# A change to a kernel

A Trainium2 kernel in Tile for eight cores. Each change is traced through the code before it is run; then its result is given, and at the end why.

## The inputs

From the reference program:

~~~python
D_MODEL = 1024
BATCH = 1
SEQ = 256
DEPTH = 1
MEM_LEN = 256
W_A = D_MODEL
A_CONV = 3
W_B = D_MODEL
B_CONV = 31
X_HEADS = 4
X_HEAD_DIM = D_MODEL // X_HEADS
W_X = X_HEADS * X_HEAD_DIM
N_BRANCH = 3
N_IN = 3 * W_A + 2 * W_B + W_X + N_BRANCH * D_MODEL
SPLITS = [W_A, 2 * W_A, 3 * W_A, 3 * W_A + 2 * W_B, 3 * W_A + 2 * W_B + W_X]
N_GROUPS = 4
EXPERTS_PER_GROUP = 8
N_EXPERTS = N_GROUPS * EXPERTS_PER_GROUP
TOP_K_IN_GROUP = 2
D_FF_EXPERT = D_MODEL // 2
EPS = 1e-6
kernel_name = "hybrid_gated_conv_xattn_hmoe"
_drawn_inputs = setup_float32
def setup_float32(seed: int = 0) -> dict:
    key = jax.random.key(0)
    ks = jax.random.split(key, 26)
    f32 = jnp.float32
    nrm = lambda k, shape, scale: jax.random.normal(k, shape, f32) * scale
    L, D = DEPTH, D_MODEL
    return {
        "x": nrm(ks[0], (BATCH, SEQ, D), 1.0),
        "mem": nrm(ks[1], (BATCH, MEM_LEN, D), 1.0),
        "mix_norm_g": 1.0 + nrm(ks[2], (L, D), 0.02),
        "mem_norm_g": 1.0 + nrm(ks[3], (L, D), 0.02),
        "w_in": nrm(ks[4], (L, D, N_IN), D ** -0.5),
        "b_gate": nrm(ks[5], (L, N_BRANCH * D), 0.02),
        "conv_a_w": nrm(ks[6], (L, A_CONV, W_A), A_CONV ** -0.5),
        "w_out_a": nrm(ks[7], (L, W_A, D), W_A ** -0.5),
        "b_glu": nrm(ks[8], (L, 2 * W_B), 0.02),
        "conv_b_w": nrm(ks[9], (L, B_CONV, W_B), B_CONV ** -0.5),
        "conv_b_b": nrm(ks[10], (L, W_B), 0.02),
        "ln_b_g": 1.0 + nrm(ks[11], (L, W_B), 0.02),
        "ln_b_b": nrm(ks[12], (L, W_B), 0.02),
        "w_out_b": nrm(ks[13], (L, W_B, D), W_B ** -0.5),
        "b_out_b": nrm(ks[14], (L, D), 0.02),
        "w_kv": nrm(ks[15], (L, D, 2 * W_X), D ** -0.5),
        "w_out_x": nrm(ks[16], (L, W_X, D), W_X ** -0.5),
        "w_o": nrm(ks[17], (L, D, D), D ** -0.5),
        "ffn_norm_g": 1.0 + nrm(ks[18], (L, D), 0.02),
        "w_group": nrm(ks[19], (L, D, N_GROUPS), D ** -0.5),
        "b_group": nrm(ks[20], (L, N_GROUPS), 0.01),
        "w_router": nrm(ks[21], (L, D, N_EXPERTS), D ** -0.5),
        "b_router": nrm(ks[22], (L, N_EXPERTS), 0.01),
        "w_gate_up": nrm(ks[23], (L, N_EXPERTS, D, 2 * D_FF_EXPERT), D ** -0.5),
        "w_down": nrm(ks[24], (L, N_EXPERTS, D_FF_EXPERT, D), D_FF_EXPERT ** -0.5),
        "final_norm_g": 1.0 + nrm(ks[25], (D,), 0.02),
    }
def setup_float32(seed=0):
    import zlib
    import numpy as np
    out = dict(_drawn_inputs(seed))
    spreads = {}
    factors = {'mem_norm_g': 8.0,
     'b_gate': 5.542,
     'b_glu': 2.888,
     'conv_b_b': 2.955,
     'ln_b_g': 28.153,
     'ln_b_b': 24.594,
     'b_out_b': 19.254,
     'b_group': 50.04,
     'b_router': 36.1,
     'final_norm_g': 7.851,
     'ffn_norm_g': 6.869}
    for name, (base, spread) in spreads.items():
        noise = np.random.default_rng([zlib.crc32(name.encode()), seed]).standard_normal(out[name].shape)
        drawn = base * np.exp(spread * noise) if base else spread * noise
        out[name] = jnp.asarray(drawn.astype(out[name].dtype))
    for name, factor in factors.items():
        out[name] = (out[name] * factor).astype(out[name].dtype)
    return out
def setup_inputs():
    return {k: jnp.asarray(v).astype(jnp.bfloat16) for k, v in setup_float32(0).items()}
~~~

## The kernel

This version passes the check below. Lines that stand in the diff are not repeated here, as marked.

~~~python
import concourse.bass as bass
from concourse import mybir
from concourse.masks import make_identity, make_upper_triangular
BF = mybir.dt.bfloat16
F16 = mybir.dt.float16
F32 = mybir.dt.float32
ALU = mybir.AluOpType
ACTF = mybir.ActivationFunctionType
AX = mybir.AxisListType
# ... lines 10 to 16 stand in the diff
        "w_gate_up": (None, eight, None, None),
        "w_down": (None, eight, None, None),
        "conv_b_w": (None, None, eight),
        "conv_a_w": (None, None, eight),
        "conv_b_b": (None, eight),
        "ln_b_g": (None, eight),
        "ln_b_b": (None, eight),
        "b_out_b": (None, eight),
        "w_out_a": (None, None, eight),
        "w_out_b": (None, None, eight),
        "w_out_x": (None, None, eight),
        "w_o": (None, None, eight),
        "w_group": (None, eight, None),
        "w_router": (None, eight, None),
    }
def kernel(tc, ins, outs):
    nc = tc.nc
    with (
        tc.sbuf_pool(name="moe", bufs=1) as mp,
        tc.sbuf_pool(name="keep", bufs=1) as kp,
        tc.psum_pool(name="ps", bufs=1) as pp,
    ):
        E = mybir.EngineType
        with tc.manual_schedule(engines={E.PE, E.Activation, E.DVE, E.Pool, E.SP}):
            body(tc, ins, outs, mp, kp, pp)
def body(tc, ins, outs, mp, kp, pp):
    nc = tc.nc
    out = outs[0]
    G = [list(range(8))]
    V, S, P, T, D = nc.vector, nc.scalar, nc.gpsimd, nc.tensor, nc.sync
    cur = []
    nbank = [0]
    def sb(shape, dt, name, tag=None, bufs=None):
        kw = {"bufs": bufs} if bufs else {}
        return cur[-1].tile(shape, dt, name=name, tag=tag or name, **kw)
    def keep(shape, dt, name):
        return kp.tile(shape, dt, name=name)
    def bank(tag="mm", bufs=6, dt=F32):
        nbank[0] += 1
        return pp.tile([128, 512 if dt == F32 else 1024], dt, name=f"b{nbank[0]}", tag=tag, bufs=bufs)
    first = tc.sbuf_pool(name="first", bufs=1)
    cur.append(first.__enter__())
    raw = sb([128, 4, 1024], BF, "raw")
    xt, mt = raw[:, 0:2], raw[:, 2:4]
    xs = ins["x"][0].rearrange("(a p) d -> p a d", p=128)
    ms = ins["mem"][0].rearrange("(a p) d -> p a d", p=128)
    def rows128(nm):
        return ins[nm][0].rearrange("(j p) -> j p", p=128)
    vsA = sb([8, 128], BF, "vsA")
    vsB = sb([55, 128], BF, "vsB")
    vsC = sb([39, 128], BF, "vsC")
    S.dma_start(out=xt[:, 0], in_=xs[:, 0])
    D.dma_start(out=xt[:, 1], in_=xs[:, 1])
    S.dma_start(out=vsA[:], in_=rows128("mix_norm_g"))
    D.dma_start(out=vsB[24:55], in_=ins["conv_b_w"][0])
    S.dma_start(out=vsB[0:16], in_=rows128("b_glu"))
    D.dma_start(out=vsC[12:36], in_=rows128("b_gate"))
    neg = keep([128, 2], F32, "neg")
    P.memset(neg[:], -0.5)
    idb = keep([128, 128], BF, "idb")
    make_identity(nc, idb[:])
    P.dma_start(out=vsB[16:24], in_=rows128("mem_norm_g"))
    P.dma_start(out=vsC[0:8], in_=rows128("ffn_norm_g"))
    for i, nm in enumerate(("conv_b_b", "ln_b_g", "ln_b_b", "b_out_b")):
        P.dma_start(out=vsC[8 + i:9 + i], in_=ins[nm][:, :])
    P.dma_start(out=vsC[36:39], in_=ins["conv_a_w"][0])
    zw = keep([128, 512], BF, "zw")
    V.memset(zw[:], 0.0)
# ... lines 85 to 91 stand in the diff
    paced = []
    def ld(o, i):
        paced.append(D.dma_start(out=o, in_=i))
    def wload(name, src, off, n):
        t = sb([128, 8, n], BF, name)
        ld(t[:], src[:, :, bass.ds(off, n)])
        return t
    def wload0(name):
        t = sb([128, 8, 128], BF, name)
        ld(t[:], ins[name][0].rearrange("(k p) n -> p k n", p=128))
        return t
    c128 = pid * 128
    head = pid // 2
    w_gl = sb([128, 2, 8, 128], BF, "w_gl")
    ld(w_gl[:, 0], wi[:, :, bass.ds(c128 + 4096, 128)])
    ld(w_gl[:, 1], wi[:, :, bass.ds(c128 + 3072, 128)])
    w_gg, w_gv = w_gl[:, 0], w_gl[:, 1]
    ld(mt, ms)
    w_q = wload("w_q", wi, head * 256 + 5120, 256)
    w_k = wload("w_k", wkv, head * 256, 256)
    w_v = wload("w_v", wkv, head * 256 + 1024, 256)
# ... lines 113 to 122 stand in the diff
    wr = sb([128, 36], BF, "wr")
    D.dma_start(out=wr[:, 0:4], in_=ins["w_group"][0])
    D.dma_start(out=wr[:, 4:36], in_=ins["w_router"][0])
    rows = keep([1, 296], BF, "rows")
    P.memset(rows[:, 32:40], 0.0)
    D.dma_start(out=rows[:, 0:4], in_=ins["b_group"][:, :])
    D.dma_start(out=rows[:, 4:36], in_=ins["b_router"][:, :])
    D.dma_start(out=rows[:, 40:168], in_=ins["final_norm_g"][:].unsqueeze(0)[:, bass.ds(c128, 128)])
    D.dma_start(out=rows[:, 168:296], in_=ins["ffn_norm_g"][:, bass.ds(c128, 128)])
    gu, dn = [], []
# ... lines 133 to 147 stand in the diff
    id32 = keep([128, 128], F32, "id32")
    make_identity(nc, id32[:])
    idf = keep([128, 128], F16, "idf")
    make_identity(nc, idf[:])
    def rsq(t):
        P.tensor_tensor(t, t, neg[:], ALU.pow)
    def collective(dsts):
        cm = tc.collective(replica_groups=G, shared_outs=[d[:] for d in dsts], sems=len(dsts))
        return cm, cm.__enter__()
    def bcast(cc, i, src, dst, pat="R p f -> S p R f", **kw):
        cc.wait_later = getattr(cc, "wait_later", [])
        kw = kw or {"repeat": pat}
        inc = cc.remote_dma_broadcast_einops(dst[:], src, remote_sem=cc.sems[i], **kw)
        cc.wait_inc(cc.sems[i], inc, acquire=[dst[:]])
    sta = sb([128, 8, 4], F32, "sta")
    cm1, cc1 = collective([sta])
    def burn(n, src=None):
# ... lines 165 to 178 stand in the diff
        return vt[:, i:i + 1]
    def tr(ps, src, a):
        for j in range(8):
            T.transpose(ps[j % 2][:, (j // 2) * 256 + a * 128:(j // 2) * 256 + a * 128 + 128], src[:, a, j * 128:(j + 1) * 128], idb[:])
    def split(ps, both, j, gc):
        sl = ps[j % 2][:, (j // 2) * 256:(j // 2) * 256 + 256]
        S.activation(both[:, 0, j], sl, ACTF.Copy, scale=col(gc + j))
        V.scalar_tensor_tensor(both[:, 1, j], sl, col(gc + j), both[:, 0, j], ALU.mult, ALU.subtract)
    def dg(eng, k):
        if eng is S:
            S.activation(dgs[:, k], idb[:], ACTF.Copy, scale=hb[:, 1 + k:2 + k])
        else:
            eng.tensor_scalar(dgs[:, k], idb[:], hb[:, 1 + k:2 + k], None, ALU.mult)
# ... lines 192 to 202 stand in the diff
    V.tensor_copy(vt[:, 10:41], vpab[:, 88:119])
    V.tensor_copy(vtr[:, 0:16], vpab[:, 64:80])
# ... lines 205 to 211 stand in the diff
    ps_g, ps_v = bank(), bank()
    rB = sb([128, 256], F32, "rB")
    rp = bank()
    def spread(src, dst):
        for a in range(2):
            T.matmul(dst[:, a * 128:(a + 1) * 128], src[:, a:a + 1].to_broadcast([128, 128]), id32[:], start=True, stop=True)
    for j in range(8):
        split(xps, xT, j, 0)
# ... lines 220 to 228 stand in the diff
    tr(mps, mt, 0)
    tr(mps, mt, 1)
    mT = sb([128, 2, 8, 256], BF, "mT")
    up = sb([128, 286], F32, "up")
    P.memset(up[:, 0:30], 0.0)
    thg = sb([128, 256], F32, "thg")
    vb = sb([128, 256], F32, "vb")
    V.tensor_tensor(thg[:], ps_g[:, 0:256], rB[:], ALU.mult)
    S.activation(thg[:], thg[:], ACTF.Tanh, bias=hb[:, 0:1], scale=0.5)
    V.tensor_tensor(vb[:], ps_v[:, 0:256], rB[:], ALU.mult)
    V.tensor_scalar(vb[:], vb[:], col(8), None, ALU.add)
    V.scalar_tensor_tensor(up[:, 30:286], thg[:], 1.0, vb[:], ALU.add, ALU.mult)
    u2 = sb([128, 2, 286], F16, "u2")
    S.copy(u2[:, 0], up[:])
    V.tensor_tensor(u2[:, 1], up[:], u2[:, 0], ALU.subtract)
    th = (pidt % 2) * 128
    thv = (pidv % 2) * 128
    ps_q = bank()
    def qproj(b):
        for j in range(8):
            for i in range(2):
                T.matmul(ps_q[:, b * 128:b * 128 + 128], w_q[:, j, b * 128:b * 128 + 128], xT[:, i, j, bass.ds(th, 128)], start=(i == 0 and j == 0), stop=(i == 1 and j == 7))
    qproj(0)
    qproj(1)
    for j in range(8):
        split(mps, mT, j, 41)
    ps_c = bank()
# ... lines 256 to 311 stand in the diff
        V.tensor_tensor(k32[:, b], kps[b][:, 0:256], rBm[:], ALU.mult)
# ... lines 313 to 341 stand in the diff
    for h1, h2 in HL:
# ... lines 343 to 359 stand in the diff
    pr = sb([128, 2, 256], F16, "pr")
# ... lines 361 to 385 stand in the diff
            c = (2 * h + m) * 128
            T.transpose(pst[:, c:c + 128], pr[:, h, m * 128:(m + 1) * 128], idf[:])
    pT = sb([128, 2, 2, 128], F16, "pT")
# ... lines 389 to 394 stand in the diff
        n = 0
        for m in range(2):
# ... lines 397 to 423 stand in the diff
        S.activation(t[:], t[:], ACTF.Tanh, bias=half[:, 2 + b:3 + b], scale=0.5)
# ... lines 425 to 438 stand in the diff
        for d in range(4):
            for b in range(2):
                T.matmul(ps_yx[:, 0:256], w_ox[:, 2 * d + b], XAv[:, d, b, h], start=(h == 0 and d == 0 and b == 0), stop=(h == 1 and d == 3 and b == 1))
# ... lines 442 to 456 stand in the diff
    P.memset(ones[:], 1.0)
    ut = keep([128, 128], F16, "ut")
    make_upper_triangular(nc, ut[:], val=1.0, diag=False)
    iot = keep([128, CAP], F32, "iot")
    P.iota(iot[:], pattern=[[1, CAP]], base=1, channel_multiplier=0, allow_small_or_imprecise_dtypes=True)
    rw_ps = bank()
    T.matmul(rw_ps[:, 0:296], onesb[:], rows[:], start=True, stop=True)
    rw = keep([128, 296], F32, "rw")
    S.copy(rw[:], rw_ps[:, 0:296])
    rbias, fg, ng = rw[:, 0:36], rw[:, 40:168], rw[:, 168:296]
    gw = keep([128, 36], F32, "gw")
    V.tensor_scalar(gw[:], wr[:], col(67), None, ALU.mult)
    ps_w = bank()
    for a in range(2):
        T.matmul(ps_w[:, a * 128:(a + 1) * 128], xo[:, a], idb[:], start=(a == 0), stop=False, skip_group_check=True)
    ps_t = bank()
    for a in range(2):
        T.matmul(ps_t[:, a * 128:(a + 1) * 128], idb[:], xo[:, a], start=(a == 0), stop=False, skip_group_check=True)
    burn(5)
    for h in range(2):
        for r in range(8):
            T.matmul(ps_w[:, 0:256], w_o[:, r], M[h][:, r], start=False, stop=(h == 1 and r == 7), skip_group_check=True)
    nT = sb([128, 256], F32, "nT", "nu")
    S.copy(nT[:], ps_w[:, 0:256])
    for a in range(2):
        for r in range(8):
            T.matmul(ps_t[:, a * 128:(a + 1) * 128], M[0][:, r, a * 128:(a + 1) * 128], w_o[:, r], start=False, stop=(a == 1 and r == 7), skip_group_check=True)
# ... lines 484 to 501 stand in the diff
    L = sb([128, 2, 37], F32, "L")
    V.tensor_reduce(L[:], Z1[:].rearrange("p r (a f) -> p a f r", a=2), AX.X, ALU.add)
    rz = sb([128, 2], F32, "rz")
    V.tensor_scalar(rz[:], L[:, :, 36], 1.0 / 1024, EPS, ALU.mult, ALU.add)
    rsq(rz[:])
    lg = sb([128, 2, 36], F32, "lg")
    for a in range(2):
        V.scalar_tensor_tensor(lg[:, a], L[:, a, 0:36], rz[:, a:a + 1], rbias, ALU.mult, ALU.add)
    Zs = sb([128, 2, 8, 128], BF, "Zs")
    for a in range(2):
        S.activation(Zs[:, a], Z[:, :, a * 128:(a + 1) * 128], ACTF.Copy, scale=rz[:, a:a + 1])
    gm = sb([128, 2], F32, "gm")
    V.tensor_reduce(gm[:], lg[:, :, 0:4], AX.X, ALU.max)
    gd = sb([128, 2, 4], F32, "gd")
    V.tensor_tensor(gd[:], lg[:, :, 0:4], gm[:].unsqueeze(2).to_broadcast([128, 2, 4]), ALU.subtract)
    pen = sb([128, 2, 4], F32, "pen")
    V.tensor_scalar(pen[:], gd[:], 0.0, -BIG, ALU.is_lt, ALU.mult)
    em = sb([128, 2, 32], F32, "em")
    V.tensor_tensor(
        em[:].rearrange("p a (g e) -> p a g e", g=4),
        lg[:, :, 4:36].rearrange("p a (g e) -> p a g e", g=4),
        pen[:].unsqueeze(3).to_broadcast([128, 2, 4, 8]), ALU.add)
    top = sb([128, 2, 8], F32, "top")
    for a in range(2):
        V.max(top[:, a], em[:, a])
    mask = sb([128, 2, 32], F16, "mask")
    V.tensor_tensor(mask[:], em[:], top[:, :, 1:2].to_broadcast([128, 2, 32]), ALU.is_ge)
    ps_p = bank()
    T.matmul(ps_p[:, 0:32], ut[:], mask[:, 0], start=True, stop=True)
    T.matmul(ps_p[:, 32:64], ut[:], mask[:, 1], start=True, stop=False)
    T.matmul(ps_p[:, 32:64], ones[:], mask[:, 0], start=False, stop=True)
    wd = sb([128, 2, 32], F32, "wd")
    V.tensor_tensor(wd[:], em[:], top[:, :, 0:1].to_broadcast([128, 2, 32]), ALU.subtract)
    pown = sb([128, 2, 4], F32, "pown")
    po = pidv * 4
    V.scalar_tensor_tensor(pown[:], ps_p[:, 0:64].rearrange("p (a e) -> p a e", a=2)[:, :, bass.ds(po, 4)], 1.0, mask[:, :, bass.ds(po, 4)], ALU.add, ALU.mult)
    sel = sb([128, 2, 4, CAP], BF, "sel")
    iotb = iot[:].unsqueeze(1).to_broadcast([128, 4, CAP])
    for a in range(2):
        V.tensor_tensor(sel[:, a], iotb, pown[:, a].unsqueeze(2).to_broadcast([128, 4, CAP]), ALU.is_equal)
    ge = sb([128, 2, 4], F32, "ge")
    S.activation(ge[:], gd[:], ACTF.Exp)
    we = sb([128, 2, 32], F32, "we")
    S.activation(we[:], wd[:], ACTF.Exp)
    zg = sb([128, 8, 4 * CAP], BF, "zg")
    for r2 in range(4):
        ps = bank()
        for r in range(2):
            for a in range(2):
                T.matmul(ps[:, r * 256:(r + 1) * 256], Zs[:, a, 2 * r2 + r], sel[:, a].rearrange("p e c -> p (e c)"), start=(a == 0), stop=(a == 1))
        (V.tensor_copy if r2 % 2 else S.copy)(zg[:, 2 * r2:2 * r2 + 2].rearrange("p r c -> p (r c)"), ps[:])
    gs = sb([128, 2], F32, "gs")
    V.tensor_reduce(gs[:], ge[:], AX.X, ALU.add)
    V.tensor_tensor(we[:], we[:], mask[:], ALU.mult)
    wsum = sb([128, 2], F32, "wsum")
    V.tensor_reduce(wsum[:], we[:], AX.X, ALU.add)
    V.tensor_tensor(wsum[:], wsum[:], gs[:], ALU.mult)
    V.reciprocal(wsum[:], wsum[:])
    V.tensor_scalar(wsum[:], wsum[:], 0.5, None, ALU.mult)
    comb = sb([128, 2, 4], F32, "comb")
    V.tensor_tensor(comb[:], we[:, :, bass.ds(po, 4)], wsum[:].unsqueeze(2).to_broadcast([128, 2, 4]), ALU.mult)
# ... lines 563 to 572 stand in the diff
        for k in range(8):
            for i in range(2):
                e = 2 * q + i
                T.matmul(ps[i * 64:(i + 1) * 64, :], zg[:, k, e * CAP:(e + 1) * CAP], gu[e][:, k, n * 512:(n + 1) * 512], start=(k == 0), stop=(k == 7))
        return ps
    def act1(q, pg):
        tg = sb([128, 512], F32, f"tg{q}")
        S.activation(tg[:], pg[:], ACTF.Tanh, scale=0.5)
        V.scalar_tensor_tensor(tg[:], tg[:], 1.0, pg[:], ALU.add, ALU.mult)
        return tg
    def act2(q, tg, pu):
        h_ = sb([128, 512], BF, f"h{q}")
        V.tensor_tensor(h_[:], tg[:], pu[:], ALU.mult)
        return h_
    def hT_(q, h_):
        ph = bank("tp", 2, BF)
        for k in range(4):
            T.transpose(ph[:, k * 128:(k + 1) * 128], h_[:, k * 128:(k + 1) * 128], idb[:])
# ... lines 591 to 605 stand in the diff
    pw = bank("tp", 2, BF)
    for a in range(2):
        for s in range(2):
            T.transpose(pw[:, s * 256 + a * 128:s * 256 + a * 128 + 128], selw[:, a].rearrange("p e c -> p (e c)")[:, s * 128:(s + 1) * 128], idb[:])
    S.copy(swT[:].rearrange("p s t -> p (s t)"), pw[:, 0:512])
# ... lines 611 to 644 stand in the diff
    V.tensor_scalar(fs[:], fs[:], 1.0 / 1024, EPS, ALU.mult, ALU.add)
    rsq(fs[:])
    ov = out[0].rearrange("(a p) d -> p a d", p=128)
    ob = [sb([128, 8, 128], BF, f"ob{a}") for a in range(2)]
    S.activation(ob[0][:], F[:, :, 0:128], ACTF.Copy, scale=fs[:, 0:1])
    V.tensor_scalar(ob[1][:], F[:, :, 128:256], fs[:, 1:2], None, ALU.mult)
    D.dma_start(out=ov[:, 1], in_=ob[1][:].rearrange("p r f -> p (r f)"))
    S.dma_start(out=ov[:, 0], in_=ob[0][:].rearrange("p r f -> p (r f)"))
    second.__exit__(None, None, None)
~~~

## The check

Each version is built for the chip and then run in the instruction-level simulator with its race detector on. The run must end, and the outputs must be finite and agree with the reference within bounds. A version can fail by a data race, a semaphore race, a deadlock, NaN or inf, wrong values, a read of memory that it has not written, or a refusal by the build. The simulator fills memory that was never written with NaN and refuses most reads of bytes that still belong to an earlier tile. Tile gives a tile its slot at its first write; tiles of one tag take their slots in the order in which the code first writes them, while other ready work may be reordered; a deadlock over slots is found when the kernel is built.

## Change 1, to the kernel above

~~~diff
--- before.py
+++ after.py
@@ -10,7 +10,7 @@
 EPS = 1e-6
 CAP = 64
 BIG = 1e30
-NT = 20
+NT = 16
 def input_shard_spec():
     eight = ("core_a", "core_b", "hbm")
     return {
@@ -85,7 +85,6 @@
     warm = keep([128, 1], F32, "warm")
     S.activation(warm[:], zw[:, 0:1], ACTF.Tanh)
     pid = D.partition_id()
-    pidt = T.partition_id()
     pidv = V.partition_id()
     wi = ins["w_in"][0].rearrange("(k p) n -> p k n", p=128)
     wkv = ins["w_kv"][0].rearrange("(k p) n -> p k n", p=128)
@@ -113,10 +112,10 @@
     w_av = wload("w_av", wi, c128, 128)
     w_gc = wload("w_gc", wi, c128 + 2048, 128)
     w_gb = wload("w_gb", wi, c128 + 1024, 128)
-    w_g = [wload(f"w_g{b}", wi, c128 + 6144 + 1024 * b, 128) for b in range(3)]
-    w_ob = wload0("w_out_b")
+    w_g = {b: wload(f"w_g{b}", wi, c128 + 6144 + 1024 * b, 128) for b in (2, 0, 1)}
     w_ox = wload0("w_out_x")
     w_oa = wload0("w_out_a")
+    w_ob = wload0("w_out_b")
     w_o = wload0("w_o")
     xo = sb([128, 2, 128], BF, "xo")
     D.dma_start(out=xo[:], in_=xs[:, :, bass.ds(c128, 128)])
@@ -133,15 +132,16 @@
     for e in range(4):
         gu.append(mp.tile([128, 8, 1024], BF, name=f"gu{e}"))
         dn.append(mp.tile([128, 4, 1024], BF, name=f"dn{e}"))
-    for q in range(2):
-        for e in (2 * q, 2 * q + 1):
-            src = ins["w_gate_up"][0, e].rearrange("(k p) n -> p k n", p=128)
-            for i in range(4):
-                ld(gu[e][:, 2 * i:2 * i + 2], src[:, 2 * i:2 * i + 2])
-        for e in (2 * q, 2 * q + 1):
-            src = ins["w_down"][0, e].rearrange("(k p) n -> p k n", p=128)
-            for i in range(2):
-                ld(dn[e][:, 2 * i:2 * i + 2], src[:, 2 * i:2 * i + 2])
+    n1 = len(paced)
+    for e in range(4):
+        src = ins["w_gate_up"][0, e].rearrange("(k p) n -> p k n", p=128)
+        for i in range(4):
+            ld(gu[e][:, 2 * i:2 * i + 2], src[:, 2 * i:2 * i + 2])
+    for e in range(4):
+        src = ins["w_down"][0, e].rearrange("(k p) n -> p k n", p=128)
+        for i in range(2):
+            ld(dn[e][:, 2 * i:2 * i + 2], src[:, 2 * i:2 * i + 2])
+    moe = paced[n1:]
     dep = mybir.DependencyInfo(mybir.DependencyClass.Sync, mybir.DependencyReason.DATA)
     for i in range(3, len(paced)):
         tc.add_manual_dep(paced[i].ins, paced[i - 3].ins.name, dep, reason="pace")
@@ -165,14 +165,15 @@
         ps = bank("tp", 2, BF)[:].bitcast(F32)
         for i in range(n):
             T.matmul(ps[:], zw[:, 0:128], zw[:], start=True, stop=True)
-    burn(5)
+    burn(7)
+    pidt = T.partition_id()
     ss = sb([128, 2], F32, "ss")
     junk = sb([128, 1024], BF, "junk")
     junk2 = sb([128, 1024], BF, "junk2", "mT")
     vt = keep([128, 68], F32, "vt")
     vtr = keep([128, 40], F32, "vtr")
-    vpa = bank()
-    vpab = vpa[:].bitcast(BF)
+    vpa = bank()[:].bitcast(BF)
+    vpab = bank()[:].bitcast(BF)
     hb = keep([128, 32], F32, "hb")
     dgs = sb([128, NT, 128], BF, "dgs")
     def col(i):
@@ -192,11 +193,12 @@
     V.scalar_tensor_tensor(junk2[:], xt[:, 0], 1.0, xt[:, 0], ALU.mult, ALU.mult, accum_out=ss[:, 0:1])
     S.activation(junk[:], xt[:, 1], ACTF.Square, accum_out=ss[:, 1:2])
     xps = [bank("tp", 2, BF) for _ in range(2)]
-    T.transpose(vpab[:, 0:8], vsA[:], idb[0:8, 0:8])
+    T.transpose(vpa[:, 0:8], vsA[:], idb[0:8, 0:8])
     tr(xps, xt, 0)
     tr(xps, xt, 1)
+    burn(2)
     T.transpose(vpab[:, 64:119], vsB[:], idb[0:55, 0:55])
-    V.tensor_copy(vt[:, 0:8], vpab[:, 0:8])
+    V.tensor_copy(vt[:, 0:8], vpa[:, 0:8])
     rs = sb([128, 2], F32, "rs")
     V.tensor_scalar(rs[:], ss[:], 1.0 / 1024, EPS, ALU.mult, ALU.add)
     rsq(rs[:])
@@ -205,7 +207,7 @@
     V.tensor_copy(vt[:, 8:10], vtr[:, 0:16].rearrange("p (s c) -> p s c", c=8)[:, :, bass.ds(pidv, 1)].rearrange("p s c -> p (s c)"))
     V.tensor_scalar(hb[:], vt[:, 9:41], 0.5, None, ALU.mult)
     V.tensor_copy(vt[:, 41:49], vpab[:, 80:88])
-    NP = NT // 2
+    NP = 10
     for k in range(NT - NP, NT):
         dg(P, k)
     xT = sb([128, 2, 8, 256], BF, "xT")
@@ -220,9 +222,10 @@
         for i in range(2):
             for ps, w in ((ps_g, w_gg), (ps_v, w_gv)):
                 T.matmul(ps[:, 0:256], w[:, j, :], xT[:, i, j], start=(i == 0 and j == 0), stop=(i == 1 and j == 7))
-        if j == 5:
+        if j == 2:
             spread(rs, rp)
-    S.copy(rB[:], rp[:, 0:256])
+        if j == 3:
+            S.copy(rB[:], rp[:, 0:256])
     for k in range(NT - NP):
         dg(S if k % 2 else V, k)
     mps = [bank("tp", 2, BF) for _ in range(2)]
@@ -256,56 +259,47 @@
     for i in range(2):
         for k in range(NT):
             T.matmul(ps_c[:, 0:256], dgs[:, k], u2[:, i, k:k + 256], start=(i == 0 and k == 0), stop=(i == 1 and k == NT - 1))
-    vpb = bank()
-    vpbb = vpb[:].bitcast(BF)
+    vpbb = bank()[:].bitcast(BF)
     T.transpose(vpbb[:, 0:39], vsC[:], idb[0:39, 0:39])
-    cv = [sb([128, 256], F32, f"cv{i}") for i in range(2)]
-    for i in range(2):
-        V.tensor_scalar(cv[i][:], up[:, NT + i:NT + i + 256], hb[:, 1 + NT + i:2 + NT + i], None, ALU.mult)
-    for k in range(NT + 2, 31):
-        c_ = cv[(k - NT) % 2]
-        V.scalar_tensor_tensor(c_[:], up[:, k:k + 256], hb[:, 1 + k:2 + k], c_[:], ALU.mult, ALU.add)
-    V.tensor_copy(vt[:, 49:61], vpbb[:, 0:12])
-    V.tensor_tensor(cv[1][:], cv[0][:], cv[1][:], ALU.add)
-    V.scalar_tensor_tensor(cv[0][:], ps_c[:, 0:256], col(57), cv[1][:], ALU.add, ALU.add)
-    ssm = sb([128, 2], F32, "ssm")
-    for a in range(2):
-        S.activation(junk[:], mt[:, a], ACTF.Square, accum_out=ssm[:, a:a + 1])
-    P.tensor_scalar(ssm[:], ssm[:], 1.0 / 1024, EPS, ALU.mult, ALU.add)
-    rsq(ssm[:])
-    def proj(w, rhs, c0=0, ps=None, js=range(8)):
-        ps = ps or bank()
+    def proj(w, rhs, c0=0):
+        ps = bank()
         n = 8 * len(rhs)
-        for j in js:
+        for j in range(8):
             for i, r in enumerate(rhs):
                 k = j * len(rhs) + i
                 T.matmul(ps[:, 0:256], w[:, j, c0:c0 + 128], r[:, j], start=(k == 0), stop=(k == n - 1))
         return ps
     mTs = [mT[:, 0], mT[:, 1]]
     xTs = [xT[:, 0], xT[:, 1]]
-    k0 = proj(w_k, mTs, 0, js=range(4))
-    ps_ct = bank()
-    for a in range(2):
-        T.matmul(ps_ct[:, a * 128:(a + 1) * 128], cv[0][:, a * 128:(a + 1) * 128], id32[:], start=True, stop=True)
-    ct = ps_ct[:, 0:256].rearrange("p (a c) -> p a c", a=2)
-    st = sb([128, 4], F32, "st")
-    V.tensor_reduce(st[:, 0:2], ct, AX.X, ALU.add)
-    for a in range(2):
-        S.activation(junk[:, 0:128], ct[:, a], ACTF.Square, accum_out=st[:, 2 + a:3 + a])
-    bcast(cc1, 0, st[:], sta)
-    cm1.__exit__(None, None, None)
-    proj(w_k, mTs, 0, k0, range(4, 8))
-    rpm = bank()
-    spread(ssm, rpm)
-    kps = [k0, proj(w_k, mTs, 128)]
-    rBm = sb([128, 256], F32, "rBm")
-    S.copy(rBm[:], rpm[:, 0:256])
+    ssm = sb([128, 2], F32, "ssm")
+    for a in range(2):
+        S.activation(junk[:], mt[:, a], ACTF.Square, accum_out=ssm[:, a:a + 1])
+    P.tensor_scalar(ssm[:], ssm[:], 1.0 / 1024, EPS, ALU.mult, ALU.add)
+    rsq(ssm[:])
     q32 = sb([128, 2, 128], F32, "q32")
     qq = sb([128, 2, 2, 128], F16, "qq")
     for b in range(2):
         V.tensor_tensor(q32[:, b], ps_q[:, b * 128:b * 128 + 128], rB[:, bass.ds(thv, 128)], ALU.mult)
     S.copy(qq[:, 0], q32[:])
     V.tensor_tensor(qq[:, 1], q32[:], qq[:, 0], ALU.subtract)
+    cv = [sb([128, 256], F32, f"cv{i}") for i in range(2)]
+    tap_ = [NT]
+    def taps(n):
+        for k in range(tap_[0], min(31, tap_[0] + n)):
+            c_ = cv[(k - NT) % 2]
+            if k < NT + 2:
+                V.tensor_scalar(c_[:], up[:, k:k + 256], hb[:, 1 + k:2 + k], None, ALU.mult)
+            else:
+                V.scalar_tensor_tensor(c_[:], up[:, k:k + 256], hb[:, 1 + k:2 + k], c_[:], ALU.mult, ALU.add)
+            tap_[0] = k + 1
+    taps(7)
+    V.tensor_copy(vt[:, 49:61], vpbb[:, 0:12])
+    kps = [proj(w_k, mTs, 0)]
+    rpm = bank()
+    spread(ssm, rpm)
+    kps.append(proj(w_k, mTs, 128))
+    rBm = sb([128, 256], F32, "rBm")
+    S.copy(rBm[:], rpm[:, 0:256])
     k32 = sb([128, 2, 256], F32, "k32")
     kk = sb([128, 2, 2, 256], F16, "kk")
     for b in range(2):
@@ -313,29 +307,13 @@
         S.copy(kk[:, 0, b], k32[:, b])
     for b in range(2):
         V.tensor_tensor(kk[:, 1, b], k32[:, b], kk[:, 0, b], ALU.subtract)
-    SG = [sb([128, 8, 256], F16, "SGh", "w_gl"), sb([128, 8, 256], F16, "SGl", "w_q")]
-    XA = sb([128, 8, 2, 256], F16, "XA", "raw")
-    XAf = XA[:].rearrange("p r h f -> p r (h f)")
-    A = sb([128, 8, 256], F16, "A", "w_k")
-    cm2, cc2 = collective([SG[0], SG[1], XAf, A])
-    V.tensor_copy(vt[:, 64:67], vpbb[:, 36:39])
-    V.tensor_copy(vtr[:, 0:24], vpbb[:, 12:36])
-    V.tensor_copy(vt[:, 61:64], vtr[:, 0:24].rearrange("p (s c) -> p s c", c=8)[:, :, bass.ds(pidv, 1)].rearrange("p s c -> p (s c)"))
-    V.tensor_copy(vt[:, 67:68], vt[:, 49:57][:, bass.ds(pidv, 1)])
-    half = keep([128, 5], F32, "half")
-    V.tensor_scalar(half[:, 0:2], vt[:, 58:60], 0.5, None, ALU.mult)
-    V.tensor_scalar(half[:, 2:5], vt[:, 61:64], 0.5, None, ALU.mult)
-    sr = sb([128, 4], F32, "sr")
-    V.tensor_reduce(sr[:], sta[:].rearrange("p r f -> p f r"), AX.X, ALU.add)
-    V.tensor_scalar(sr[:], sr[:], 1.0 / 1024, None, ALU.mult)
-    lv = sb([128, 2], F32, "lv")
-    V.tensor_tensor(lv[:], sr[:, 0:2], sr[:, 0:2], ALU.mult)
-    V.tensor_tensor(lv[:], sr[:, 2:4], lv[:], ALU.subtract)
-    V.tensor_scalar(lv[:], lv[:], 0.0, EPS, ALU.max, ALU.add)
-    rsq(lv[:])
-    nu = sb([128, 2, 128], F32, "nu")
-    for a in range(2):
-        V.tensor_scalar(nu[:, a], ct[:, a], sr[:, a:a + 1], lv[:, a:a + 1], ALU.subtract, ALU.mult)
+    def vproj(a):
+        ps = bank()
+        for i in range(2):
+            for j in range(8):
+                T.matmul(ps[:, 0:256], mT[:, i, j, a * 128:(a + 1) * 128], w_v[:, j, :], start=(i == 0 and j == 0), stop=(i == 1 and j == 7))
+        return ps
+    vps = [vproj(0)]
     ps_s = bank()
     HL = ((0, 0), (0, 1), (1, 0))
     n = 0
@@ -343,17 +321,8 @@
         for b in range(2):
             T.matmul(ps_s[:, 0:256], qq[:, h1, b], kk[:, h2, b], start=(n == 0), stop=(n == 5))
             n += 1
-    def vproj(a):
-        ps = bank()
-        for i in range(2):
-            for j in range(8):
-                T.matmul(ps[:, 0:256], mT[:, i, j, a * 128:(a + 1) * 128], w_v[:, j, :], start=(i == 0 and j == 0), stop=(i == 1 and j == 7))
-        return ps
-    vps = [vproj(0)]
-    ps_n = bank()
-    for a in range(2):
-        T.matmul(ps_n[:, a * 128:(a + 1) * 128], nu[:, a], id32[:], start=True, stop=True)
     vps.append(vproj(1))
+    taps(3)
     mx = sb([128, 1], F32, "mx")
     sm = sb([128, 1], F32, "sm")
     pe = sb([128, 256], F32, "pe")
@@ -361,25 +330,30 @@
     V.tensor_reduce(mx[:], ps_s[:, 0:256], AX.X, ALU.max)
     V.tensor_scalar(mx[:], mx[:], -0.0625, None, ALU.mult)
     S.activation(pe[:], ps_s[:, 0:256], ACTF.Exp, bias=mx[:], scale=0.0625, accum_out=sm[:])
-    lth = sb([128, 256], F32, "lth", "thg")
-    S.activation(lth[:], ps_n[:, 0:256], ACTF.Tanh, bias=half[:, 1:2], scale=half[:, 0:1])
-    ls = sb([128, 256], F32, "ls", "vb")
+    taps(2)
     V.reciprocal(sm[:], sm[:])
     V.tensor_scalar(pe[:], pe[:], sm[:], None, ALU.mult)
     S.copy(pr[:, 0], pe[:])
+    taps(1)
     V.tensor_tensor(pr[:, 1], pe[:], pr[:, 0], ALU.subtract)
-    V.tensor_scalar(ls[:], ps_n[:, 0:256], half[:, 0:1], half[:, 1:2], ALU.mult, ALU.add)
-    V.scalar_tensor_tensor(ls[:], lth[:], 1.0, ls[:], ALU.add, ALU.mult)
-    sp = sb([128, 2, 256], F16, "sp")
-    S.copy(sp[:, 0], ls[:])
-    V.tensor_tensor(sp[:, 1], ls[:], sp[:, 0], ALU.subtract)
-    bcast(cc2, 0, sp[:, 0], SG[0])
-    bcast(cc2, 1, sp[:, 1], SG[1])
+    taps(9)
+    V.tensor_tensor(cv[1][:], cv[0][:], cv[1][:], ALU.add)
+    V.scalar_tensor_tensor(cv[0][:], ps_c[:, 0:256], col(57), cv[1][:], ALU.add, ALU.add)
     vv = sb([128, 2, 2, 256], F16, "vv")
     for a in range(2):
         S.activation(vv[:, a, 0], vps[a][:, 0:256], ACTF.Copy, scale=ssm[:, a:a + 1])
         V.scalar_tensor_tensor(vv[:, a, 1], vps[a][:, 0:256], ssm[:, a:a + 1], vv[:, a, 0], ALU.mult, ALU.subtract)
     ps_av = proj(w_av, xTs)
+    ps_ct = bank()
+    for a in range(2):
+        T.matmul(ps_ct[:, a * 128:(a + 1) * 128], cv[0][:, a * 128:(a + 1) * 128], id32[:], start=True, stop=True)
+    ct = ps_ct[:, 0:256].rearrange("p (a c) -> p a c", a=2)
+    st = sb([128, 4], F32, "st")
+    g_st = V.tensor_reduce(st[:, 0:2], ct, AX.X, ALU.add)
+    for a in range(2):
+        S.activation(junk[:, 0:128], ct[:, a], ACTF.Square, accum_out=st[:, 2 + a:3 + a])
+    bcast(cc1, 0, st[:], sta)
+    cm1.__exit__(None, None, None)
     pst = bank("tp", 2, F16)
     for h in range(2):
         for m in range(2):
@@ -389,6 +363,15 @@
     S.copy(pT[:].rearrange("p h m t -> p (h m t)"), pst[:, 0:512])
     rB2 = sb([128, 256], F32, "rB2")
     V.tensor_tensor(rB2[:], rB[:], rB[:], ALU.mult)
+    av = sb([128, 256], F32, "av", "k32")
+    V.tensor_tensor(av[:], ps_av[:, 0:256], rB2[:], ALU.mult)
+    V.tensor_copy(vt[:, 64:67], vpbb[:, 36:39])
+    V.tensor_copy(vtr[:, 0:24], vpbb[:, 12:36])
+    V.tensor_copy(vt[:, 61:64], vtr[:, 0:24].rearrange("p (s c) -> p s c", c=8)[:, :, bass.ds(pidv, 1)].rearrange("p s c -> p (s c)"))
+    V.tensor_copy(vt[:, 67:68], vt[:, 49:57][:, bass.ds(pidv, 1)])
+    half = keep([128, 5], F32, "half")
+    V.tensor_scalar(half[:, 0:2], vt[:, 58:60], 0.5, None, ALU.mult)
+    V.tensor_scalar(half[:, 2:5], vt[:, 61:64], 0.5, None, ALU.mult)
     ps_gc = proj(w_gc, xTs)
     ps_x = bank()
     for b in range(2):
@@ -397,27 +380,56 @@
             for h1, h2 in HL:
                 T.matmul(ps_x[:, b * 128:(b + 1) * 128], vv[:, m, h1, b * 128:(b + 1) * 128], pT[:, h2, m], start=(n == 0), stop=(n == 5))
                 n += 1
-    av = sb([128, 256], F32, "av", "k32")
-    V.tensor_tensor(av[:], ps_av[:, 0:256], rB2[:], ALU.mult)
-    xb = sb([128, 2, 256], F16, "xb")
-    S.copy(xb[:, 0], ps_x[:, 0:256])
-    V.tensor_tensor(xb[:, 1], ps_x[:, 0:256], xb[:, 0], ALU.subtract)
-    bcast(cc2, 2, xb[:].rearrange("p h f -> p (h f)"), XAf)
+    SG = [sb([128, 8, 256], F16, "SGh", "w_gl"), sb([128, 8, 256], F16, "SGl", "w_q")]
+    XA = sb([128, 8, 2, 256], F16, "XA", "raw")
+    XAf = XA[:].rearrange("p r h f -> p r (h f)")
+    A = sb([128, 8, 256], F16, "A", "w_k")
+    M = [sb([128, 8, 256], F16, "Mh", "mT"), sb([128, 8, 256], F16, "Ml", "w_v")]
+    Z1 = keep([128, 8, 74], F32, "Z1")
+    Z = keep([128, 8, 256], BF, "Z")
+    cm2, cc2 = collective([XAf, A, SG[0], SG[1], M[0], M[1], Z1, Z])
     ga = sb([128, 258], F32, "ga")
     P.memset(ga[:, 0:2], 0.0)
     V.tensor_tensor(ga[:, 2:258], ps_gc[:, 0:256], av[:], ALU.mult)
-    ps_gb = proj(w_gb, xTs)
+    xb = sb([128, 2, 256], F16, "xb")
+    S.copy(xb[:, 0], ps_x[:, 0:256])
+    g_xb = V.tensor_tensor(xb[:, 1], ps_x[:, 0:256], xb[:, 0], ALU.subtract)
+    bcast(cc2, 0, xb[:].rearrange("p h f -> p (h f)"), XAf)
+    sr = sb([128, 4], F32, "sr")
+    V.tensor_reduce(sr[:], sta[:].rearrange("p r f -> p f r"), AX.X, ALU.add)
+    V.tensor_scalar(sr[:], sr[:], 1.0 / 1024, None, ALU.mult)
+    lv = sb([128, 2], F32, "lv")
+    V.tensor_tensor(lv[:], sr[:, 0:2], sr[:, 0:2], ALU.mult)
+    V.tensor_tensor(lv[:], sr[:, 2:4], lv[:], ALU.subtract)
+    V.tensor_scalar(lv[:], lv[:], 0.0, EPS, ALU.max, ALU.add)
+    rsq(lv[:])
     ca_ = sb([128, 256], F32, "ca_", "cv1")
     V.tensor_scalar(ca_[:], ga[:, 0:256], col(64), None, ALU.mult)
     for k in (1, 2):
         V.scalar_tensor_tensor(ca_[:], ga[:, k:k + 256], col(64 + k), ca_[:], ALU.mult, ALU.add)
+    nu = sb([128, 2, 128], F32, "nu")
+    for a in range(2):
+        V.tensor_scalar(nu[:, a], ct[:, a], sr[:, a:a + 1], lv[:, a:a + 1], ALU.subtract, ALU.mult)
     V.scalar_tensor_tensor(ca_[:], ca_[:], 1.0 / 64, rB[:], ALU.mult, ALU.mult)
+    ps_gb = proj(w_gb, xTs)
     ab = sb([128, 256], F16, "ab")
     V.tensor_tensor(ab[:], ps_gb[:, 0:256], ca_[:], ALU.mult)
-    bcast(cc2, 3, ab[:], A)
-    cm2.__exit__(None, None, None)
+    bcast(cc2, 1, ab[:], A)
+    ps_n = bank()
+    for a in range(2):
+        T.matmul(ps_n[:, a * 128:(a + 1) * 128], nu[:, a], id32[:], start=True, stop=True)
+    lth = sb([128, 256], F32, "lth", "thg")
+    S.activation(lth[:], ps_n[:, 0:256], ACTF.Tanh, bias=half[:, 1:2], scale=half[:, 0:1])
+    ls = sb([128, 256], F32, "ls", "vb")
+    V.tensor_scalar(ls[:], ps_n[:, 0:256], half[:, 0:1], half[:, 1:2], ALU.mult, ALU.add)
+    V.scalar_tensor_tensor(ls[:], lth[:], 1.0, ls[:], ALU.add, ALU.mult)
+    sp = sb([128, 2, 256], F16, "sp")
+    S.copy(sp[:, 0], ls[:])
+    g_sp = V.tensor_tensor(sp[:, 1], ls[:], sp[:, 0], ALU.subtract)
+    bcast(cc2, 2, sp[:, 0], SG[0])
+    bcast(cc2, 3, sp[:, 1], SG[1])
     sg = []
-    for b in (1, 2, 0):
+    for b in (2, 0, 1):
         ps = proj(w_g[b], xTs)
         t = sb([128, 256], F32, f"sg{b}")
         V.tensor_tensor(t[:], ps[:, 0:256], rB[:], ALU.mult)
@@ -425,14 +437,7 @@
         c = 32.0 if b == 0 else 0.5
         S.activation(t[:], t[:], ACTF.Copy, scale=c, bias=c)
         sg.append(t)
-    sg = [sg[2], sg[0], sg[1]]
-    M = [sb([128, 8, 256], F16, "Mh", "mT"), sb([128, 8, 256], F16, "Ml", "w_v")]
-    Z1 = keep([128, 8, 74], F32, "Z1")
-    Z = keep([128, 8, 256], BF, "Z")
-    cm3, cc3 = collective([M[0], M[1], Z1, Z])
-    ps_yb = proj(w_ob, SG)
-    mb = sb([128, 256], F32, "mb", "cv1")
-    V.scalar_tensor_tensor(mb[:], ps_yb[:, 0:256], col(60), sg[1][:], ALU.add, ALU.mult)
+    sg = [sg[1], sg[2], sg[0]]
     ps_yx = bank()
     XAv = XA[:].rearrange("p (d th) h (b t) -> p d b h th t", th=2, b=2)
     for h in range(2):
@@ -442,15 +447,17 @@
     ps_ya = proj(w_oa, [A])
     mx_ = sb([128, 256], F32, "mx_", "k32")
     V.tensor_tensor(mx_[:], ps_yx[:, 0:256], sg[2][:], ALU.mult)
-    V.tensor_tensor(mb[:], mb[:], mx_[:], ALU.add)
     ma = sb([128, 256], F32, "ma", "q32")
     V.tensor_tensor(ma[:], ps_ya[:, 0:256], sg[0][:], ALU.mult)
-    V.tensor_tensor(ma[:], ma[:], mb[:], ALU.add)
+    V.tensor_tensor(mx_[:], ma[:], mx_[:], ALU.add)
+    ps_yb = proj(w_ob, SG)
+    V.scalar_tensor_tensor(ma[:], ps_yb[:, 0:256], col(60), sg[1][:], ALU.add, ALU.mult)
+    V.tensor_tensor(ma[:], ma[:], mx_[:], ALU.add)
     mg = sb([128, 2, 256], F16, "mg", "rBm")
     S.copy(mg[:, 0], ma[:])
-    V.tensor_tensor(mg[:, 1], ma[:], mg[:, 0], ALU.subtract)
-    bcast(cc3, 0, mg[:, 0], M[0])
-    bcast(cc3, 1, mg[:, 1], M[1])
+    g_mg = V.tensor_tensor(mg[:, 1], ma[:], mg[:, 0], ALU.subtract)
+    bcast(cc2, 4, mg[:, 0], M[0])
+    bcast(cc2, 5, mg[:, 1], M[1])
     onesb = keep([1, 128], BF, "onesb")
     P.memset(onesb[:], 1.0)
     ones = keep([128, 128], F16, "ones")
@@ -484,18 +491,21 @@
     ps_l = bank()
     for a in range(2):
         T.matmul(ps_l[:, a * 64:a * 64 + 36], nT[:, a * 128:(a + 1) * 128], gw[:], start=True, stop=True)
+    burn(6)
     jk = sb([128, 128], F32, "jk", "vb")
     pay = keep([128, 2, 37], F32, "pay")
     for a in range(2):
         S.activation(jk[:], ps_t[:, a * 128:(a + 1) * 128], ACTF.Square, accum_out=pay[:, a, 36:37])
     V.tensor_copy(pay[:, :, 0:36], ps_l[:, 0:128].rearrange("p (a f) -> p a f", a=2)[:, :, 0:36])
-    bcast(cc3, 2, pay[:].rearrange("p a f -> p (a f)"), Z1)
+    bcast(cc2, 6, pay[:].rearrange("p a f -> p (a f)"), Z1)
     xnew = keep([128, 2, 128], F32, "xnew")
     V.tensor_copy(xnew[:].rearrange("p a f -> p (a f)"), ps_t[:, 0:256])
     zx = keep([128, 2, 128], BF, "zx")
-    V.tensor_tensor(zx[:], xnew[:], ng.unsqueeze(1).to_broadcast([128, 2, 128]), ALU.mult)
-    bcast(cc3, 3, zx[:].rearrange("p a f -> p (a f)"), Z)
-    cm3.__exit__(None, None, None)
+    g_zx = V.tensor_tensor(zx[:], xnew[:], ng.unsqueeze(1).to_broadcast([128, 2, 128]), ALU.mult)
+    bcast(cc2, 7, zx[:].rearrange("p a f -> p (a f)"), Z)
+    cm2.__exit__(None, None, None)
+    for i, g in ((0, g_st), (2, g_sp), (5, g_mg), (7, g_zx)):
+        tc.add_manual_dep(moe[i].ins, g.ins.name, dep, reason="exchange first")
     first.__exit__(None, None, None)
     second = tc.sbuf_pool(name="second", bufs=1, reuse_waits="tile")
     cur.append(second.__enter__())
@@ -563,10 +573,10 @@
     selw = sb([128, 2, 4, CAP], BF, "selw")
     for a in range(2):
         V.tensor_tensor(selw[:, a], sel[:, a], comb[:, a].unsqueeze(2).to_broadcast([128, 4, CAP]), ALU.mult)
-    Y = sb([128, 8, 256], BF, "Y")
+    Y = [sb([128, 8, 128], BF, f"Y{a}") for a in range(2)]
     F = sb([128, 8, 130 * 2], BF, "F")
     F32v = F[:].bitcast(F32)
-    cm4, cc4 = collective([Y, F32v])
+    cm4, cc4 = collective([Y[0], Y[1], F32v])
     swT = sb([128, 2, 256], BF, "swT")
     def gate_up(q, n):
         ps = bank()
@@ -591,15 +601,6 @@
         hT = sb([128, 4, 128], BF, f"hT{q}")
         S.copy(hT[:].rearrange("p k s -> p (k s)"), ph[:, 0:512])
         return hT
-    def down(q, hT):
-        yb = sb([128, 1024], BF, f"yb{q}")
-        for n in range(2):
-            ps = bank()
-            for k in range(4):
-                for i in range(2):
-                    T.matmul(ps[i * 64:(i + 1) * 64, :], hT[:, k, i * 64:(i + 1) * 64], dn[2 * q + i][:, k, n * 512:(n + 1) * 512], start=(k == 0), stop=(k == 3))
-            (S.copy if n else V.tensor_copy)(yb[:, n * 512:(n + 1) * 512], ps[:])
-        return yb
     pg0 = gate_up(0, 0)
     tg0 = act1(0, pg0)
     pu0 = gate_up(0, 1)
@@ -611,34 +612,48 @@
     h0 = act2(0, tg0, pu0)
     pg1 = gate_up(1, 0)
     tg1 = act1(1, pg1)
+    hT0 = hT_(0, h0)
     pu1 = gate_up(1, 1)
-    hT0 = hT_(0, h0)
     h1 = act2(1, tg1, pu1)
-    y0 = down(0, hT0)
+    yb = [sb([128, 1024], BF, f"yb{q}") for q in range(2)]
+    pcs = {(a, n): bank() for n in range(2) for a in range(2)}
+    def down(q, n, hT):
+        ps = bank("tp", 2)
+        for k in range(4):
+            for i in range(2):
+                T.matmul(ps[i * 64:(i + 1) * 64, :], hT[:, k, i * 64:(i + 1) * 64], dn[2 * q + i][:, k, n * 512:(n + 1) * 512], start=(k == 0), stop=(k == 3))
+        (S.copy if n else V.tensor_copy)(yb[q][:, n * 512:(n + 1) * 512], ps[:])
+    def combine(q, n, a):
+        T.matmul(pcs[a, n][:], swT[:, q, a * 128:(a + 1) * 128], yb[q][:, n * 512:(n + 1) * 512], start=(q == 0), stop=(q == 1))
+    down(0, 0, hT0)
     hT1 = hT_(1, h1)
-    y1 = down(1, hT1)
-    ysb = [y0, y1]
-    Pt = sb([128, 8, 2, 128], BF, "Pt")
-    pcs = {}
-    for a in range(2):
-        for n in range(2):
-            pcs[a, n] = bank()
-            for q in range(2):
-                T.matmul(pcs[a, n][:], swT[:, q, a * 128:(a + 1) * 128], ysb[q][:, n * 512:(n + 1) * 512], start=(q == 0), stop=(q == 1))
-            (S.copy if n else V.tensor_copy)(Pt[:, 4 * n:4 * n + 4, a], pcs[a, n][:].rearrange("p (r f) -> p r f", r=4))
-    bcast(cc4, 0, Pt[:].rearrange("p s a f -> p s (a f)"), Y, rearrange="R p S f -> S p R f")
+    down(0, 1, hT0)
+    down(1, 0, hT1)
+    for n in range(2):
+        for a in range(2):
+            combine(0, n, a)
+    down(1, 1, hT1)
+    Pt = sb([128, 2, 8, 128], BF, "Pt")
+    for n in range(2):
+        for a in range(2):
+            combine(1, n, a)
+            (S.copy if a else V.tensor_copy)(Pt[:, a, 4 * n:4 * n + 4].rearrange("p r f -> p (r f)"), pcs[a, n][:])
+    burn(5)
+    for a in range(2):
+        bcast(cc4, a, Pt[:, a], Y[a], rearrange="R p S f -> S p R f")
     fin = keep([128, 130 * 2], BF, "fin")
     fin32 = fin[:].bitcast(F32)
     xf = sb([128, 2, 128], F32, "xf")
     fj = sb([128, 128], F32, "fj")
     psf = bank()
-    for r in range(8):
-        T.matmul(psf[:, 0:256], idb[:], Y[:, r], start=(r == 0), stop=(r == 7))
+    for a in range(2):
+        for r in range(8):
+            T.matmul(psf[:, a * 128:(a + 1) * 128], idb[:], Y[a][:, r], start=(r == 0), stop=(r == 7))
     V.tensor_tensor(xf[:].rearrange("p a f -> p (a f)"), psf[:, 0:256], xnew[:].rearrange("p a f -> p (a f)"), ALU.add)
     V.tensor_tensor(fin[:, 0:256].rearrange("p (a f) -> p a f", a=2), xf[:], fg.unsqueeze(1).to_broadcast([128, 2, 128]), ALU.mult)
     for a in range(2):
         S.activation(fj[:], xf[:, a], ACTF.Square, accum_out=fin32[:, 128 + a:129 + a])
-    bcast(cc4, 1, fin32, F32v)
+    bcast(cc4, 2, fin32, F32v)
     cm4.__exit__(None, None, None)
     fs = sb([128, 2], F32, "fs")
     V.tensor_reduce(fs[:], F32v[:, :, 128:130].rearrange("p r a -> p a r"), AX.X, ALU.add)
~~~

### Trace

1. The diff, hunk by hunk.
   - `NT` goes from 20 to 16: `dgs` and the PE/Vector tap split change.
   - `pidt` moves after a longer `burn(7)`.
   - The `w_g` list becomes a dict, loaded in order 2, 0, 1; the `w_out_b` load moves later.
   - Expert loads are reordered and a `moe` list is kept.
   - `vpa` and `vpab` become two "mm" banks.
   - A new `burn(2)` stands between `tr(xps, xt, 1)` and the `vsB` transpose.
   - `NP` is 10; the `rp` spread and `rB` copy move into the j loop.
   - The middle is reordered: taps in pieces, `vproj`, `ps_ct`, `cc1`.
   - `cm2` and `cm3` merge into one collective of 8 semaphores.
   - `sg`, `ma` and `mx_` are reordered; four manual deps run from expert loads to exchange producers.
   - `Y` is split in two, `down` moves to "tp" banks, and the combine is interleaved.

2. Taps. With `NT = 16` and `NP = 10`, Pool makes `dgs` 6..15, and S and V make 0..5. The PE convolves k = 0..15. `taps(7)` covers 16..22, `taps(3)` 23..25, `taps(2)` 26..27, `taps(1)` 28, and `taps(9)` 29..30. Taps 16 and 17 initialise `cv[0]` and `cv[1]`, since `k < NT + 2`. The last read is `up[:, 30:286]`, inside 286 columns. Each tap is used once before `cv[1] = cv[0] + cv[1]`. Closed.

3. `vpa`/`vpab`. `vpa[:, 0:8]` is written from `vsA` and read into `vt[:, 0:8]`. `vpab[:, 64:119]` is written from `vsB`, and the reads at 64:80, 80:88 and 88:119 lie inside it. No unwritten column is read.

4. The new `burn(2)`. Its body is `ps = bank("tp", 2, BF)[:].bitcast(F32)`, then matmuls into `ps`. So each call makes a fresh "tp" tile, and "tp" has 2 slots. Is one free at that point?
   - The earlier `burn(7)` tile has no reader, so its slot frees after its last matmul.
   - `xps = [bank("tp", 2, BF) for _ in range(2)]` then takes two tiles. `tr(xps, xt, 0)` writes `xps[0]` at j = 0 and `xps[1]` at j = 1, so both slots are held.
   - Readers of `xps` are only in `split(xps, xT, j, 0)`, for j = 0..7. The last read of `xps[0]` is at j = 6 and of `xps[1]` at j = 7. All are written after `burn(2)`.
   So the `burn(2)` tile can get a slot only once seven splits have read `xps[0]`, or eight have read `xps[1]`.

5. Can those splits run while the PE stands at `burn(2)`? Each split ends with `V.scalar_tensor_tensor(both[:, 1, j], sl, col(gc + j), both[:, 0, j], ...)` on Vector.
   - Before the first split in Vector's order stand `V.tensor_copy(vt[:, 10:41], vpab[:, 88:119])`, `V.tensor_copy(vtr[:, 0:16], vpab[:, 64:80])` and `V.tensor_copy(vt[:, 41:49], vpab[:, 80:88])`.
   - All read `vpab`, whose only write is `T.transpose(vpab[:, 64:119], vsB[:], idb[0:55, 0:55])`, on the PE directly after `burn(2)`.
   The circle is: `burn(2)` waits for the splits; the splits stand behind the `vpab` copies; the copies wait for the `vsB` transpose; the transpose stands behind `burn(2)`.

6. Does something break the circle? The body runs under `tc.manual_schedule(engines={E.PE, E.Activation, E.DVE, E.Pool, E.SP})`, which names both PE and DVE and so reads as keeping their written order. The Trainium skill's PSUM page says that Vector queues are strict FIFO and that matmuls start and complete in program order, so no Vector instruction overtakes another and no matmul overtakes another once emitted. Scalar can perform its half of the first two splits early, since `col(0..7)` comes from `vpa`, but the Vector half still holds the slot. A third "tp" slot does not exist: 6 "mm" plus 2 "tp" fill the 8 banks. Only a scheduler free to depart from the written order would escape. In the passing code the only burn near here came before `xps`, and the single `vpa` bank's transposes had no "tp" request between them. The finding is a slot deadlock.

7. Other "tp" users. `mps` comes after all `xps` splits, and `pst` after the `mps` splits. The later `burn(6)` follows tiles whose readers are already written. In the tail, `hT0`'s bank is read by an S copy, and each `down` bank is read at once. These close.

8. "mm" banks. At `ps_s` the live tiles are `ps_c`, `vpbb` and `vps[0]`; both `kps` and `rpm` have had their reads. With `ps_s` and `vps[1]` that makes five of six. `ps_c` is read only after `mx` reads `ps_s`, so strict rotation would give `ps_s` the slot of `ps_c`, six tiles back, and would block. Slots come from a free pool at first write, so `ps_s` can take a `kps` or `rpm` slot. This closes on that basis.

9. Merged collective. `XA`, `SG`, `A` and `M` take the slots of `raw`, `w_gl`, `w_q`, `w_k`, `mT` and `w_v`. The last readers (`ssm` squares, `ps_g`/`ps_v`, `qproj`, `kps`, `vproj(1)`) all precede `collective([XAf, A, SG[0], SG[1], M[0], M[1], Z1, Z])`. Semaphore indices 0..7 each get one `bcast`, matching the order of the buffers. Each `bcast` acquires its own destination, so the reads before `cm2.__exit__` have a wait.

10. Branch sums. `sg` is built as (2, 0, 1), and `[sg[1], sg[2], sg[0]]` restores 0, 1, 2. `ma` holds branch a, is added into `mx_`, is rewritten with branch b, and is then added to `mx_`. The three-branch sum is kept.

11. Tail. `Pt[:, a]` is [128, 8, 128] and lands in `Y[a]`. `psf` columns `a*128..` match the order of `xnew`. The second group's start in that bank clears bits, not the finished data. The four `pcs` banks are separate, so interleaved starts do not disturb one another.

12. Manual deps. `moe[0]`, `moe[2]`, `moe[5]` and `moe[7]` wait on `g_st`, `g_sp`, `g_mg` and `g_zx`. No later load printed on SP feeds those producers. How the collective issues its DMAs is not shown. No failure is shown here.

13. Weighing. The first obstacle is `burn(2)`, early in the kernel and independent of data or timing: a third "tp" tile is requested while both `xps` tiles await reads that stand behind a transpose the PE has not reached. The build should report a slot deadlock. The remaining doubt is whether the scheduler may reorder Vector or PE work under `manual_schedule`. No other fault was found.

Verdict before the run: it deadlocks (chance of passing: 6 in 100).

### Result

The version deadlocked.

~~~text
concourse.bass_interp.DeadlockException: Deadlock detected!
Tile b6_267 (needed by I-268, InstMatmult from kernel.py::167) is waiting for a slot of tag 'tp' of pool 'ps' (bufs=2); all of that tag's slots are held by b4_248, b5_249.
If the tiles on a line above must be live at the same time, raise bufs= for their tag or give some of them another tag.
Core 0, ins I-189, InstDMACopy from kernel.py::93 deadlocked waiting for instruction I-623, InstTensorReduce from kernel.py::352 to complete in instruction I-189
Core 0, ins I-190, InstDMACopy from kernel.py::93 deadlocked waiting for instruction I-189, InstDMACopy from kernel.py::93 to start in instruction I-190
Core 0, ins I-191, InstDMACopy from kernel.py::93 deadlocked waiting for instruction I-741, InstTensorTensor from kernel.py::428 to complete in instruction I-191
Core 0, ins I-191, InstDMACopy from kernel.py::93 deadlocked waiting for instruction I-190, InstDMACopy from kernel.py::93 to start in instruction I-191
Core 0, ins I-194, InstDMACopy from kernel.py::93 deadlocked waiting for instruction I-861, InstTensorTensor from concourse/kerne
~~~

## Trying a fix

Steps 4 and 5 found this fault. `b4_248` and `b5_249` are the two `xps` tiles, and `b6_267`, needed by I-268 at line 167, is the `burn(2)` tile. The waits of I-189, I-190 and I-191 follow from the halt; the message is cut at I-194. The filler needs a bank outside "tp".

~~~diff
--- before.py
+++ after.py
@@ -197,5 +197,7 @@
     tr(xps, xt, 0)
     tr(xps, xt, 1)
-    burn(2)
+    ps_b = bank()
+    for i in range(2):
+        T.matmul(ps_b[:], zw[:, 0:128], zw[:], start=True, stop=True)
     T.transpose(vpab[:, 64:119], vsB[:], idb[0:55, 0:55])
     V.tensor_copy(vt[:, 0:8], vpa[:, 0:8])
~~~

At the filler only `vpa` and `vpab` can hold "mm" slots, so `ps_b` gets a slot at once and has no reader to wait for. With `ps_g`, `ps_v` and `rp` the count is at most six, and no later tile needs `ps_b` alive. The two matmuls keep their place before the `vsB` transpose. The later burns follow "tp" tiles already read. The merged collective, the manual dependencies and the left-out lines remain the risk, since the run stopped before them. Chance of passing: 80 in 100.

The patched version passed the check.

The run confirms that the filler closes the deadlock once it draws from "mm", and that the manual dependencies and the merged collective pass; the patched version was not run on a chip. The patch cures the fault and gives up no part of the change: both matmuls stay before the `vsB` transpose. One correction: "only `vpa` and `vpab` can hold "mm" slots" at the filler is off, since `vpab` is first written after it.

## Why change 1 failed

The rule that decides the case is that a tile waits at its first write for a free slot of its tag; it comes from the message and the check's description. Before the change, the PE went from `tr(xps, xt, 1)` straight to the `vsB` transpose and asked for no "tp" slot between them. Both `xps` tiles could therefore stay unread until the `vpab` copies had run.

On a chip. The build stops while the instructions are being ordered, so no program exists and nothing reaches a chip.

The trace in hindsight. The forecast was right, by the right cause. Steps 4 and 5 decided it.

Step 8 holds: at `ps_s` the tiles `ps_c`, `vpbb` and `vps[0]` are live, and `ps_s` and `vps[1]` make five of six. In the patched version `ps_c` is still six "mm" tiles before `ps_s`, so strict rotation would block there too; that version passes, which bears out the free pool.

Two side remarks elsewhere are off. Step 1 says that the `rp` spread moves into the j loop: it stood there already, at `j == 5`, and moves to `j == 2`; only the `rB` copy moves in. Step 4 says that a slot frees once seven splits have read `xps[0]` or eight have read `xps[1]`: four splits read each tile, and the last of them are the seventh and the eighth split in order. The circle does not rest on those counts.

One remark in step 6 is false: that the passing code's `vpa` transposes "had no "tp" request between them". The two `xps` tiles are first written by `tr` between those transposes and take their slots there; what was absent was a third "tp" tile.

Step 6's doubt, whether `manual_schedule` allows an escape by reordering, is settled: it did not. Step 12 rested on unseen collective issue; the patched version keeps those four dependencies and passes.

To carry over. When a helper that allocates a tile is called at a new place, count the live tiles of its tag there, and check whether the reads that would free a slot depend on an instruction written after the call on the same engine.
